# A change to a kernel

A Trainium2 kernel in Tile. Each change is traced through the code before it is run; then its result is given, and at the end why.

## The inputs

From the reference program:

~~~python
D_MODEL = 1024
BATCH = 1
SEQ = 128
DEPTH = 2
DEC_BATCH = 1
DEC_SEQ = 1024
PAST_LEN = 128
GRID_W = 64
N_EVEN = (DEPTH + 1) // 2
N_ODD = DEPTH // 2
EPS = 1e-6
H_A = 4
DH_A = D_MODEL // 8
W_A = H_A * DH_A
CHUNK_A = 128
FORGET_BIAS = 3.0
HQ_B = 8
HKV_B = 2
G_B = HQ_B // HKV_B
DH_B = D_MODEL // 16
W_B = HQ_B * DH_B
QBLOCK = 128
ROPE_THETA = 10000.0
H_C = 16
DH_C = D_MODEL // 16
W_C = H_C * DH_C
WIN_R_MAX = 8
WIN_C = 16
EVEN_SIZES = (W_A, W_A, W_A, W_A, 4 * H_A, W_B, HKV_B * DH_B, HKV_B * DH_B, W_A + W_B)
IN_EVEN = 4 * W_A + 4 * H_A + W_B + 2 * HKV_B * DH_B + W_A + W_B
IN_ODD = 4 * W_C
kernel_name = 'hybrid_mlstm_gqa_natten_diffusion_step'
_drawn_inputs = setup_inputs
def setup_inputs(seed: int = 0) -> dict:
    key = jax.random.key(seed)
    ks = jax.random.split(key, 32)
    nrm = lambda k, shape, s=1.0: s * jax.random.normal(k, shape, jnp.float32)
    gate_offset = jnp.tile(jnp.repeat(jnp.array([0.0, FORGET_BIAS], jnp.float32), H_A), 2)
    return {
        'x_prompt': nrm(ks[0], (BATCH, SEQ, D_MODEL)),
        'x_sample': nrm(ks[1], (DEC_BATCH, DEC_SEQ, D_MODEL)),
        'state_mlstm_C': nrm(ks[2], (DEC_BATCH, N_EVEN, 2, H_A, DH_A, DH_A), 0.1),
        'state_mlstm_n': nrm(ks[3], (DEC_BATCH, N_EVEN, 2, H_A, DH_A), 0.1),
        'state_mlstm_m': nrm(ks[4], (DEC_BATCH, N_EVEN, 2, H_A)),
        'cache_gqa_k': nrm(ks[5], (DEC_BATCH, N_EVEN, HKV_B, PAST_LEN, DH_B)),
        'cache_gqa_v': nrm(ks[6], (DEC_BATCH, N_EVEN, HKV_B, PAST_LEN, DH_B)),
        'cache_na_k': nrm(ks[7], (DEC_BATCH, N_ODD, H_C, PAST_LEN, DH_C)),
        'cache_na_v': nrm(ks[8], (DEC_BATCH, N_ODD, H_C, PAST_LEN, DH_C)),
        'c': nrm(ks[9], (DEC_BATCH, D_MODEL)),
        'c_ctx': nrm(ks[10], (D_MODEL,)),
        'w_mod': nrm(ks[11], (DEPTH, D_MODEL, 3 * D_MODEL), 0.5 * D_MODEL ** -0.5),
        'b_mod': nrm(ks[12], (DEPTH, 3 * D_MODEL), 0.01),
        'g_pre': 1.0 + nrm(ks[13], (DEPTH, D_MODEL), 0.05),
        'g_post': 1.0 + nrm(ks[14], (DEPTH, D_MODEL), 0.05),
        'w_in_ab': nrm(ks[15], (N_EVEN, D_MODEL, IN_EVEN), D_MODEL ** -0.5),
        'b_gates_ab': gate_offset + nrm(ks[16], (N_EVEN, 4 * H_A), 0.1),
        'g_hnorm_a': 1.0 + nrm(ks[17], (N_EVEN, W_A), 0.05),
        'g_qnorm_b': 1.0 + nrm(ks[18], (N_EVEN, DH_B), 0.05),
        'g_knorm_b': 1.0 + nrm(ks[19], (N_EVEN, DH_B), 0.05),
        'w_out_ab': nrm(ks[20], (N_EVEN, W_A + W_B, D_MODEL), (W_A + W_B) ** -0.5),
        'w_in_c': nrm(ks[21], (N_ODD, D_MODEL, IN_ODD), D_MODEL ** -0.5),
        'rpb_c': nrm(ks[22], (N_ODD, H_C, 2 * WIN_R_MAX - 1, 2 * WIN_C - 1), 0.1),
        'w_out_c': nrm(ks[23], (N_ODD, W_C, D_MODEL), W_C ** -0.5),
    }
def setup_inputs(seed=0):
    import zlib
    import numpy as np
    out = dict(_drawn_inputs(seed))
    spreads = {}
    factors = {'state_mlstm_C': 5.92,
     'state_mlstm_n': 21.922,
     'state_mlstm_m': 6.874,
     'cache_gqa_k': 8.0,
     'cache_gqa_v': 6.962,
     'g_post': 2.746,
     'g_hnorm_a': 4.561,
     'g_qnorm_b': 8.0,
     'rpb_c': 4.813}
    for name, (base, spread) in spreads.items():
        noise = np.random.default_rng([zlib.crc32(name.encode()), seed]).standard_normal(out[name].shape)
        drawn = base * np.exp(spread * noise) if base else spread * noise
        out[name] = __import__('jax').numpy.asarray(drawn.astype(out[name].dtype))
    for name, factor in factors.items():
        out[name] = (out[name] * factor).astype(out[name].dtype)
    return out
~~~

## The kernel

This version passes the check below. Parts that the changes do not touch are left out, as marked.

~~~python
import itertools
from contextlib import ExitStack, contextmanager
import numpy as np
import concourse.bass as bass
import concourse.tile as tile
from concourse import mybir
from concourse._compat import with_exitstack
F32 = mybir.dt.float32
F32R = mybir.dt.float32r
AF = mybir.ActivationFunctionType
ALU = mybir.AluOpType
AX = mybir.AxisListType
PSUM = bass.MemoryType.PSUM
DRAM = bass.MemoryType.DRAM
P = 128
D = 1024
KB = D // P
T = 1152
NT = 9
NC = 3
CW = 384
HA = 4
DHB = 64
EPS = 1e-6
NEG = -1e30
NSLOT = 35
BANKS = {"pj": 2, "s": 3, "tr": 1, "ptr": 1, "o": 1}
TOKG = ((2576, 256, "kv"), (2064, 256, "q0"), (2320, 256, "q1"))
def chunk_order(d):
    return list(range(8)) if d == 0 else list(range(7, -1, -1))
class Kern:
    def __init__(self, ctx, tc, a, dbg):
        self.tc, self.nc, self.a, self.dbg = tc, tc.nc, a, dbg
        mk = lambda n, **k: ctx.enter_context(tc.tile_pool(name=n, bufs=1, **k))
        self.cp = mk("const")
        self.up = mk("slots")
        self.wp = mk("stage")
        self.sp = mk("small")
        self.dp = mk("scratch", space=DRAM)
        self.pp = mk("psum", space=PSUM)
        self.uid = 0
        self.flip = 0
        self.turn = 0
    @contextmanager
    def phase(self, n, *tags):
        with self.tc.tile_pool(name=self.name(n), bufs=1, reuse_waits="tile") as tp:
            self.tp = tp
            for t in tags:
                self.t(*t)
            yield
    def name(self, n):
        self.uid += 1
        return f"{n}_{self.uid}"
    def u(self, shape, dt=F32, n="u"):
        return self.up.tile(shape, dt, tag="u", bufs=NSLOT, name=self.name(n))
    def ytile(self):
        return self.up.tile([P, T], F32, tag="y", bufs=1, name=self.name("y"))
    def st(self, shape, dt=F32, n="st"):
        return self.wp.tile(shape, dt, tag="st", bufs=3, name=self.name(n))
    def t(self, tag, bufs, shape, dt=F32):
        return self.tp.tile(shape, dt, tag=tag, bufs=bufs, name=self.name(tag))
    def sm(self, w, n="sm"):
        return self.sp.tile([P, w], F32, tag=f"sm{(w + 15) // 16}", bufs=16, name=self.name(n))
    def smg(self, w):
        return self.sp.tile([P, 4], F32, tag="smg", bufs=16, name=self.name("smg"))[:, :w]
    def ring(self, n, bufs, more=()):
        ts = [self.u([P, 2, 512], n=n) for _ in range(bufs // 2)] + list(more)
        turn = itertools.cycle([t[:, i] for t in ts for i in range(t.shape[1])])
        return lambda: next(turn)
    def const(self, shape, n, dt=F32):
        return self.cp.tile(shape, dt, tag=n, name=n)
    def ps(self, tag, dt=F32):
        return self.pp.tile([P, 512], dt, tag=tag, bufs=BANKS[tag], name=self.name(tag))
    def evac(self, out, in_):
        self.flip ^= 1
        if self.flip:
            self.nc.scalar.copy(out, in_)
        else:
            self.nc.vector.tensor_copy(out, in_)
    def flipped(self, out, in_):
        self.nc.tensor.transpose(out, in_, self.ident)
    def split(self, hi, lo, src, eng_hi=None, eng_lo=None):
        nc = self.nc
        if eng_hi is nc.vector:
            nc.vector.tensor_copy(hi, src)
        else:
            nc.scalar.copy(hi, src)
        (eng_lo or nc.gpsimd).tensor_tensor(lo, src, hi.bitcast(F32), ALU.subtract)
    def raw(self):
        return self.wp.tile([P, D], F32, tag="raw", bufs=2, name=self.name("raw"))
    def weights(self, src, vec="", raw=None, new=None):
        nc = self.nc
        if raw is None:
            raw = self.raw()
            nc.sync.dma_start(raw, src)
        hi, lo = (new(n) if new else self.u([P, D], F32R, n) for n in ("whi", "wlo"))
        self.split(hi, lo, raw, eng_hi=nc.vector if vec == "hi" else None, eng_lo=nc.vector if vec == "lo" else None)
        return hi, lo
    def rstd(self, out, ss, n):
        nc = self.nc
        w = ss.shape[-1]
        nc.gpsimd.tensor_scalar(out, ss, 1.0 / n, EPS, ALU.mult, ALU.add)
        nc.gpsimd.tensor_tensor(out, out, self.mhalf[:, :w], ALU.pow)
    def setup(self):
        nc, a = self.nc, self.a
# ... lines 106 to 115 left out
        nc.vector.tensor_copy(self.identr, self.ident)
        self.mhalf = self.const([P, 16], "mhalf")
        nc.vector.memset(self.mhalf, -0.5)
        self.zero = self.const([P, 1], "zero")
        nc.vector.memset(self.zero, 0.0)
        th = self.sm(16)
        nc.scalar.activation(th, self.par[:, 0:16], AF.Tanh, scale=0.5)
        sl = self.sm(16)
        nc.vector.scalar_tensor_tensor(sl, th, 1.0, self.par[:, 0:16], ALU.add, ALU.mult)
        self.cT = self.const([P, KB, 32], "cT")
# ... lines 126 to 130 left out
        self.csd = self.dp.tile([2 * KB, P], F32, name="csd")
        self.x1d = self.dp.tile([T, D], F32, name="x1d")
        self.ggd = self.dp.tile([2, KB, 2, P], F32, name="ggd")
        self.rbd = self.dp.tile([HA * NC, 4, CW], F32, name="rbd")
        self.yd = self.dp.tile([8, P, T], F32, name="yd")
        self.gzd = self.dp.tile([4, P, T], F32, name="gzd")
    def cond_rows(self):
        nc, sl = self.nc, self.sl
        nc.vector.tensor_scalar(sl, sl, 0.5, None, ALU.mult)
        pt = self.ps("ptr")
        nc.tensor.transpose(pt[: 2 * KB, :P], sl, self.ident)
        cr = self.st([2 * KB, P], n="cr")
        nc.vector.tensor_copy(cr, pt[: 2 * KB, :P])
        nc.sync.dma_start(self.csd, cr)
    def mod_load(self, g):
        ws = []
        for q in range(2):
            wm = self.u([P, 4, 256], n="wm")
            self.nc.sync.dma_start(wm.rearrange("p a b -> p (a b)"), self.a["w_mod"][g, :, q * D : (q + 1) * D])
            ws.append(wm)
        return ws
    def mod_first(self, k, ws):
        nc = self.nc
        m = self.mod0[:, k]
        pm = self.ps("pj")
        for q, wm in enumerate(ws):
            for kk in range(4):
                b = 32 * kk
                nc.tensor.matmul(pm[b : b + 32, :256], self.cT[:, 4 * q + kk, :], wm[:, kk, :], start=q == 0, stop=q == 1, tile_position=(0, b))
            if q == 0:
                yield
        acc, p2 = self.st([P, 256], n="acc"), pm[:, 256:260]
        nc.scalar.copy(acc, pm[:, :256])
        for j in range(2):
            nc.tensor.matmul(p2[:, 2 * j : 2 * j + 2], acc[:, j * P : (j + 1) * P], self.sel, start=True, stop=True)
        bias = self.par[:, 16 + k : 16 + k + KB + 1 : KB, None].to_broadcast([P, 2, 2])
        nc.vector.tensor_tensor(m, p2.rearrange("p (b r) -> p b r", r=2), bias, ALU.add)
        nc.vector.scalar_tensor_tensor(m[:, 1], m[:, 1], 1.0, self.par[:, 64 + k : 65 + k].to_broadcast([P, 2]), ALU.add, ALU.mult)
    def mod_end(self, m, l, kind, lo=0, hi=KB):
# ... lines 170 to 175 left out
        if kind == 2:
            nc.vector.tensor_tensor(m, m, col(84 + 8 * l), ALU.mult)
            pt = self.ps("ptr")
            nc.tensor.transpose(pt[:16, :P], m.rearrange("p k r -> p (k r)"), self.ident)
            rows = self.st([16, P], n="gr")
            nc.vector.tensor_copy(rows, pt[:16, :P])
            nc.sync.dma_start(self.ggd[l].rearrange("k r p -> (k r) p"), rows)
    def mods_rest(self):
        nc, a = self.nc, self.a
        mp = self.const([P, 2, 4, KB, 2], "mp")
        junk = self.t("mj", 1, [P, 512])
        def load(hf, q):
            w = self.u([P, 2, 512], n="wm")
            nc.sync.dma_start(w.rearrange("p b k -> p (b k)"), a["w_modT"][hf, q])
            return w
        steps = [(hf, q) for hf in range(2) for q in range(16)]
        nxt = load(0, 0)
        for hf in range(2):
            cb = self.t("cb", 1, [P, 2, 512])
            nc.sync.dma_start(cb.rearrange("p r (k f) -> p r k f", f=P), self.csd.rearrange("(o r k) f -> o r k f", o=1, r=2)[:, :, 4 * hf : 4 * hf + 4, :].to_broadcast([P, 2, 4, P]))
            for q in range(16):
# ... lines 197 to 199 left out
                for b in range(2):
                    for r in range(2):
                        nc.vector.tensor_tensor_reduce(junk, w[:, b, :], cb[:, r, :], 1.0, 0.0, ALU.mult, ALU.add, mp[:, hf, q // 4, 2 * (q % 4) + b, r : r + 1])
                yield
        for j, (l, kind) in enumerate(((0, 2), (1, 0), (1, 1), (1, 2))):
            m = self.const([P, KB, 2], f"mod{l}{kind}")
            nc.vector.tensor_tensor(m, mp[:, 0, j], mp[:, 1, j], ALU.add)
            self.mod_end(m, l, kind)
            if kind < 2:
                (self.shift, self.scale)[kind][l] = m
    def chunk(self, n):
        return [(self.u([P, 3, CW], F32R, n + "h"), self.u([P, 3, CW], F32R, n + "l")) for _ in range(3)]
    def norm_in(self, xt, tmp, xn):
        nc = self.nc
        ss = self.sm(1)
        nc.scalar.activation(tmp, xt, AF.Square, accum_out=ss)
        rs = self.sm(1)
        self.rstd(rs, ss, D)
        nc.vector.tensor_scalar(xn, xt, rs, 1.0, ALU.mult, ALU.mult)
    def load_xT(self, c):
        ts = []
        for g in range(3):
            n = 3 if g < 2 else 2
            t = self.u([P, 3, CW], n="xT")
            self.nc.sync.dma_start(t[:, :n].rearrange("p k t -> p (k t)"), self.a["xT"][c, :, 3 * g * CW : (3 * g + n) * CW])
            ts.append(t[:, :n])
        return ts
    def squares(self, xt):
        s = [self.t(f"s{g}", 1, [P, 3, CW])[:, : x.shape[1]] for g, x in enumerate(xt)]
        act = lambda g, a, b: self.nc.scalar.activation(s[g][:, a:b], xt[g][:, a:b], AF.Square)
        dve = lambda g, a: self.nc.vector.tensor_tensor(s[g][:, a], xt[g][:, a], xt[g][:, a], ALU.mult)
        return s, act, dve
    def means(self, pt, n, x):
        for i in range(3):
            o = CW + 3 * n + i
            self.nc.tensor.matmul(pt[:, o : o + 1], x[:, i * P : (i + 1) * P], self.mean, start=True, stop=True)
    def rms_rows(self, pt, n=1):
        nc = self.nc
        rs = self.sm(3)
        nc.vector.tensor_scalar(rs, pt[:, CW : CW + 3], EPS, None, ALU.add)
        for j in range(1, n):
            nc.vector.tensor_tensor(rs, rs, pt[:, CW + 3 * j : CW + 3 * j + 3], ALU.add)
        nc.gpsimd.tensor_tensor(rs, rs, self.mhalf[:, :3], ALU.pow)
        for i in range(3):
            nc.tensor.matmul(pt[:, i * P : (i + 1) * P], rs[:, i : i + 1].to_broadcast([P, P]), self.ident, start=True, stop=True)
        r = self.t("R", 2, [P, CW])
        nc.scalar.copy(r, pt[:, :CW])
        return pt[:, :CW], r
    def rms_cols(self, xt):
        s, act, dve = self.squares(xt)
        for g in range(3):
            act(g, 0, s[g].shape[1])
        for x, y in ((s[0], s[1]), (s[0][:, :2], s[2]), (s[0][:, 0], s[0][:, 1]), (s[0][:, 0], s[0][:, 2])):
            self.nc.vector.tensor_tensor(x, x, y, ALU.add)
        pt = self.ps("ptr")
        self.means(pt, 0, s[0][:, 0])
        return self.rms_rows(pt)
    def rms_first(self, xt, mod):
        add = lambda x, y: self.nc.vector.tensor_tensor(x, x, y, ALU.add)
        s, act, dve = self.squares(xt)
        pt = self.ps("ptr")
        act(0, 0, 3)
        add(s[0][:, 0], s[0][:, 1])
        add(s[0][:, 0], s[0][:, 2])
        self.means(pt, 0, s[0][:, 0])
        act(1, 0, 2)
        dve(1, 2)
        self.means(pt, 1, s[1][:, 2])
        next(mod)
        act(2, 0, 1)
        dve(2, 1)
        add(s[1][:, :2], s[2])
        add(s[1][:, 0], s[1][:, 1])
        self.means(pt, 2, s[1][:, 0])
        for _ in mod:
            pass
        return self.rms_rows(pt, 3)
    def norm_cols(self, h, c, xt, rms, ks, pool=()):
        nc = self.nc
        sh, sc = self.shift[0], self.scale[0]
        for k in ks:
            x, r1 = xt[k // 3][:, k % 3], rms[k > 0 or c > 0]
            f = self.t("full", 4, [P, CW])
            hh, hl = self.act(h, k, c)
            for r, s in ((0, slice(0, CW)),) if c < 2 else ((0, slice(0, 2 * P)), (1, slice(2 * P, CW))):
                s1, s2 = sc[:, k, r : r + 1], sh[:, k, r : r + 1]
                nc.vector.scalar_tensor_tensor(f[:, s], x[:, s], s1, r1[:, s], ALU.mult, ALU.mult)
                if k in pool:
                    nc.scalar.activation(f[:, s], f[:, s], AF.Identity, bias=s2)
                else:
                    nc.scalar.activation(hh[:, s], f[:, s], AF.Identity, bias=s2)
                    nc.vector.scalar_tensor_tensor(hl[:, s], f[:, s], s2, hh[:, s].bitcast(F32), ALU.add, ALU.subtract)
            if k in pool:
                self.split(hh, hl, f)
    def norm_out(self, l, h, i, xn, full):
        nc = self.nc
        r = 0 if i < 8 else 1
        sh, sc = self.shift[l], self.scale[l]
        for g in range(2):
            pt = self.ps(("tr", "ptr")[g])
            for j in range(4):
                k = 4 * g + j
                self.flipped(pt[:, j * P : (j + 1) * P], xn[:, k * P : (k + 1) * P])
            for j in range(4):
                k = 4 * g + j
                o, s1, s2 = pt[:, j * P : (j + 1) * P], sc[:, k, r : r + 1], sh[:, k, r : r + 1]
                if j % 2:
                    nc.scalar.activation(full[:, k, :], o, AF.Identity, scale=s1, bias=s2)
                else:
                    nc.vector.tensor_scalar(full[:, k, :], o, s1, s2, ALU.mult, ALU.add)
        o = (i % 3) * P
        for kt, (hh, hl) in enumerate(h[i // 3]):
            n = 3 if kt < 2 else 2
            f = full[:, 3 * kt : 3 * kt + n, :]
            self.split(hh[:, :n, o : o + P], hl[:, :n, o : o + P], f, eng_lo=(nc.gpsimd, nc.vector, nc.vector)[kt])
    def act(self, h, k, c, lo=0, hi=CW):
        hh, hl = h[c][k // 3]
        return hh[:, k % 3, lo:hi], hl[:, k % 3, lo:hi]
    def feat(self, h, w, evac, chunks=range(NC)):
        for c in chunks:
            ps = self.ps("pj")
            self.feat_part(ps, h, w, c, range(KB))
            evac(c, ps[:, :CW])
    def feat_part(self, ps, h, w, c, ks):
        nc = self.nc
        whi, wlo = w
        for k in ks:
            hh, hl = self.act(h, k, c)
            a, b = whi[:, k * P : (k + 1) * P], wlo[:, k * P : (k + 1) * P]
            nc.tensor.matmul(ps[:, :CW], a, hh, start=k == 0, stop=False)
            nc.tensor.matmul(ps[:, :CW], a, hl, start=False, stop=False)
            nc.tensor.matmul(ps[:, :CW], b, hh, start=False, stop=k == KB - 1)
    def tok(self, h, i, rhs, width):
        c, o = i // 3, (i % 3) * P
        return self.rows_by(lambda k: self.act(h, k, c, o, o + P), rhs, width)
    def rows_by(self, lhs, rhs, width):
        nc = self.nc
        ps = self.ps("pj")
        for k in range(KB):
            hh, hl = lhs(k)
            a, b = rhs(k)
            nc.tensor.matmul(ps[:, :width], hh, a, start=k == 0, stop=False)
            nc.tensor.matmul(ps[:, :width], hh, b, start=False, stop=False)
            nc.tensor.matmul(ps[:, :width], hl, a, start=False, stop=k == KB - 1)
        return ps[:, :width]
    def silu_gate(self, out, ps):
        nc = self.nc
        th = self.st([P, CW], n="th")
        nc.scalar.activation(th, ps, AF.Tanh, scale=0.5)
        nc.gpsimd.tensor_scalar(th, th, 0.5, 0.5, ALU.mult, ALU.add)
        nc.vector.tensor_tensor(out, th, ps, ALU.mult)
    def gates_proj(self, h):
        nc, a = self.nc, self.a
        raw = self.st([P, KB, 16], n="graw")
        nc.sync.dma_start(raw.rearrange("p a b -> p (a b)"), a["w_gate"])
        wg = self.u([P, KB, 64], F32R, "wg")
        nc.vector.memset(wg.bitcast(F32), 0.0)
        self.split(wg[:, :, 0:16], wg[:, :, 32:48], raw)
        gT = self.u([16, T], n="gT")
        def part(ps, c, ks):
            for k in ks:
                hh, hl = self.act(h, k, c)
                nc.tensor.matmul(ps[:64, :CW], wg[:, k, :], hh, start=k == 0, stop=False)
                nc.tensor.matmul(ps[:64, :CW], wg[:, k, :], hl, start=False, stop=k == KB - 1)
        def end(c, ps):
            cross = self.st([16, CW], n="cross")
            nc.scalar.copy(cross, ps[32:48, :CW])
            for o, x, y in self.rows(gT, c, ps[0:16, :CW], cross):
                nc.vector.tensor_tensor(o, x, y, ALU.add)
        return gT, part, end
    def gates(self, gT):
# ... lines 371 to 375 left out
        line = self.t("line", 1, [1, 5, 72])
        bg = self.sm(2)
        nc.sync.dma_start(bg[:72, :], a["b_gates"])
        m0 = self.sm(8)[:1, :]
        nc.sync.dma_start(m0, a["m0"])
        pt = self.ps("tr")
# ... lines 382 to 387 left out
        prv = pr[:, : NT * 16].rearrange("p (a b) -> p a b", b=16)
        rows = []
        asm = tk[:, 144:288].rearrange("p (q a b) -> p q a b", q=2, b=8)
        for kind in range(2):
# ... lines 392 to 394 left out
        for kind in range(2):
# ... lines 396 to 398 left out
            nc.vector.tensor_scalar(r, pt[:72, :P], bg[:72, kind : kind + 1], None, ALU.add)
            rows.append(r)
        li, fg = rows
        lf = next(g72)
        nc.vector.scalar_tensor_tensor(lf, fg, -1.0, fg, ALU.mult, ALU.min)
# ... lines 404 to 410 left out
        A, WK, F, M, W = (q5[:, j, :] for j in range(5))
        nc.vector.tensor_tensor(A, li, b, ALU.subtract)
        cm = next(g72)
        nc.vector.tensor_tensor_scan(cm, cst, A, NEG, ALU.mult, ALU.max)
        ab = self.sm(2)
        nc.vector.tensor_copy(ab[:72, 0:1], cm[:, P - 1 : P])
        nc.vector.tensor_copy(ab[:72, 1:2], b[:, P - 1 : P])
# ... lines 418 to 459 left out
        pt = self.ps("tr")
# ... lines 461 to 471 left out
        pt = self.ps("tr")
# ... lines 473 to 483 left out
    def by_cols(self, t):
        return t.rearrange("p (j r c) -> p j r c", r=16, c=8)
    def by_rows(self, t):
        return t.rearrange("p (r j c) -> p r j c", j=8, c=8)
    def rows(self, out, c, *ins):
        n = 3 if c < 2 else 2
        o = out[:, : 8 * P].rearrange("p (r j c) -> p j r c", j=8, c=8)[:, 3 * c : 3 * c + n]
        yield (o, *(self.by_cols(x[:, : n * P]) for x in ins))
        if c == 2:
            yield (out[:, 8 * P :], *(x[:, 2 * P :] for x in ins))
    def cols(self, t, ch):
        if ch == 8:
            return t[:, 8 * P :]
        return t[:, : 8 * P].rearrange("p (j r c) -> p r j c", j=8, r=16)[:, 2 * ch : 2 * ch + 2]
    def mlstm_proj(self, hd):
        nc = self.nc
        new = lambda n: self.u(([P, NT, P + (n == "v")] if n in "kv" else [P, T]), n=n)
        o = {}
        def tok3(src, dst):
            for g in range(NC):
                pt = self.ps("ptr")
                for i in range(3):
                    s = (3 * g + i) * P
                    self.flipped(pt[:, i * P : (i + 1) * P], src[:, s : s + P])
                self.evac(dst[:, 3 * g : 3 * g + 3, 0:P], pt[:, :CW].rearrange("p (a b) -> p a b", b=P))
        def qev(c, ps):
            if c == 0:
                o["q"] = new("qT")
            for y, x in self.rows(o["q"], c, ps):
                self.evac(y, x)
        def kev(c, ps):
            if c == 0:
                o["kT"] = new("kT")
            for y, x in self.rows(o["kT"], c, ps):
                nc.scalar.activation(y, x, AF.Copy, scale=float(P) ** -0.5)
            if c == 2:
                o["k"] = new("k")
                tok3(o["kT"], o["k"])
        def vev(c, ps):
            if c == 0:
                o["vT"] = new("vT")
            for y, x in self.rows(o["vT"], c, ps):
                self.evac(y, x)
            if c == 2:
                v = o["v"] = new("v")
                nc.vector.memset(v[:, :, P], 1.0)
                tok3(o["vT"], v)
        def oev(c, ps):
            if c == 0:
                o["g"] = new("gate")
            g = o["g"][:, c * CW : (c + 1) * CW]
            nc.scalar.activation(g, ps, AF.Tanh, scale=0.5)
            nc.gpsimd.tensor_scalar(g, g, 1.0, self.ghn[:, hd : hd + 1], ALU.add, ALU.mult)
        def zev(c, ps):
            z = self.st([P, CW], n="z")
            self.silu_gate(z, ps)
            g = o["g"][:, c * CW : (c + 1) * CW]
            nc.vector.tensor_tensor(g, g, z, ALU.mult)
        return lambda: [o[n] for n in ("q", "kT", "k", "v", "g")], (qev, kev, vev, oev, zev)
    def load_c0(self, hd, late=None):
        c0 = self.cp.tile([P, 2, P], F32, tag="c0", bufs=2, name=self.name("c0"))
        if late is not None:
            self.nc.gpsimd.tensor_copy(c0[:, :, 0], late)
        self.nc.sync.dma_start(c0, self.a["C0"].rearrange("(d h) v k -> h v d k", d=2)[hd])
        return c0
    def mlstm_start(self, hd):
        nc, a = self.nc, self.a
        cs = [self.u([P, 8, P + 1], n="cs") for _ in range(2)]
        order = [chunk_order(d) for d in range(2)]
        c0 = self.c0[hd]
        pt = self.ps("ptr")
        for d in range(2):
            self.flipped(pt[:, d * P : (d + 1) * P], c0[:, d, :])
        for d in range(2):
            nc.vector.tensor_copy(cs[d][:, order[d][0], 0:P], pt[:, d * P : (d + 1) * P])
            nc.gpsimd.tensor_copy(cs[d][:, order[d][0], P : P + 1], self.n0T[:, 4 * d + hd : 4 * d + hd + 1])
        return cs, order
    def decays_load(self, hd, g):
        t = self.t("e", 3, [P, 4, CW])
        self.nc.scalar.dma_start(t.rearrange("p a l -> p (a l)"), self.rbd[3 * hd + g : 3 * hd + g + 1].rearrange("q a l -> q (a l)").to_broadcast([P, 4 * CW]))
        return t
    def decays(self, hd, g, t):
        nc = self.nc
        e, wb = t[:, 0:2], t[:, 2:4]
        ev = e.rearrange("p d (c l) -> p d c l", l=P)
        av = self.nat[:, 0, 3 * g : 3 * g + 3, :].rearrange("p c (d h) -> p h d c", d=2)[:, hd]
        nc.gpsimd.tensor_tensor(ev, av[:, :, :, None].to_broadcast([P, 2, 3, P]), ev, ALU.subtract)
        for d in range(2):
            s = 1 if d == 0 else -1
            nc.gpsimd.affine_select(out=ev[:, d], in_=ev[:, d], pattern=[[0, 3], [s, P]], compare_op=ALU.is_ge, fill=NEG, base=0, channel_multiplier=-s)
        ef = e.rearrange("p d l -> p (d l)")
        nc.scalar.activation(ef, ef, AF.Exp)
        return e, wb
# ... lines 577 to 580 left out
        def update(chs):
            kw = self.t("kw", 2, [P, 2, P])
            for d in range(2):
                nc.gpsimd.tensor_tensor(kw[:, d, :], k[:, chs[d], :], nat[:, 1, chs[d], 4 * d + hd : 4 * d + hd + 1].to_broadcast([P, P]), ALU.mult)
            pu = self.ps("o")
            for d in range(2):
                nc.tensor.matmul(pu[:, d * P1 : (d + 1) * P1], kw[:, d, :], v[:, chs[d], :], start=True, stop=True)
            return [pu[:, d * P1 : (d + 1) * P1] for d in range(2)]
# ... lines 589 to 600 left out
        pt = self.ps("tr")
# ... lines 602 to 613 left out
        ts, self.ts = self.ts, []
# ... lines 615 to 686 left out
        ss = self.sm(nh)
        for hh in range(nh):
            nc.scalar.activation(hv(sq)[:, hh], hv(ps)[:, hh], AF.Square, accum_out=ss[:, hh : hh + 1])
        rs = self.sm(nh)
# ... lines 691 to 699 left out
    def gqa_weights(self, g):
        a = self.a
        return [self.weights(a["w_tok"][g, :, q * D : (q + 1) * D], "lo") for q in range(2)]
    def key_stack(self, k, K, bank="ptr"):
        nc = self.nc
        pt = self.ps(bank)[:, :P]
        self.flipped(pt, k)
        same = lambda t, x: t[:, None, :].to_broadcast(list(x.shape)) if len(x.shape) > 2 else t
        for hh in range(2):
            b, r = slice(hh * DHB, hh * DHB + DHB), slice(DHB - hh * DHB, 2 * DHB - hh * DHB)
            hi = K[hh][b]
            nc.scalar.copy(hi, same(pt[b], hi))
            nc.vector.tensor_tensor(K[2 + hh][b], same(pt[b], hi), hi.bitcast(F32), ALU.subtract)
            nc.vector.tensor_copy(K[hh][r], hi.bitcast(F32))
    def key_stack2(self, k, cols):
        nc = self.nc
        kd = self.t("kd", 1, [P, 4, 2, DHB], F32R)
        hi = kd[:, 0:2, 0, :]
        nc.scalar.copy(hi, k)
        nc.gpsimd.tensor_tensor(kd[:, 2, :, :], k, hi.bitcast(F32), ALU.subtract)
        nc.vector.tensor_copy(kd[:, 0:2, 1, :], hi.bitcast(F32))
        pt = self.ps("ptr", F32R)
        for j in range(3):
            nc.tensor.transpose(pt[:, j * P : (j + 1) * P], kd[:, j].rearrange("p a b -> p (a b)"), self.identr)
        cols(pt[:, : 3 * P].bitcast(F32))
# ... lines 725 to 752 left out
    def gqa_q(self, h, g, w, Qs, early):
# ... lines 754 to 756 left out
        Q = []
# ... lines 758 to 779 left out
    def zb(self, h):
        nc, a = self.nc, self.a
        for j in range(4):
            gz = self.u([P, T], n="gz")
            w = self.weights(a["w_ab"][20 + j], "lo")
            if j == 2:
                self.gqa_tables()
            if j == 3:
                ahead = self.gqa_weights(0)
            self.feat(h, w, lambda c, ps: self.silu_gate(gz[:, c * CW : (c + 1) * CW], ps))
            nc.scalar.dma_start(self.gzd[j], gz)
        return ahead
    def gqa_terms(self, q, kv, K, o=slice(None)):
        return (q, K[kv][:, o]), (q, K[2 + kv][:, o])
# ... lines 794 to 834 left out
    def gqa_apply(self, pts, V, po):
        for kt in range(NT):
            for hh in range(2):
                b = hh * DHB
                self.nc.tensor.matmul(po[b : b + DHB, :], V[:, kt, :], pts[hh][kt // 2][:, kt % 2 * 256 : (kt % 2 + 1) * 256], start=kt == 0, stop=kt == NT - 1, tile_position=(0, b))
    def gqa_gate(self, j):
        gz = self.u([P, T], n="gz")
        self.nc.sync.dma_start(gz, self.gzd[j])
        return gz
    def gqa(self, Q, gz, early, between):
        kv = lambda j: j // 2
        V = lambda t, j: t[..., kv(j) * DHB : (kv(j) + 1) * DHB]
# ... lines 847 to 849 left out
        def tiles(out):
            for j, i in itertools.islice(todo, 2):
                if early:
                    out.append(early.pop(0))
                else:
                    prs = []
                    yield from self.gqa_scores(q(j, i), kv(j), place[i % 2], prs)
                    out.append(prs)
# ... lines 858 to 889 left out
    def put_y(self, k, o, po, gz, y):
        nc = self.nc
        nc.vector.tensor_tensor(y[:, o], po[:, : o.stop - o.start], gz[:, o], ALU.mult)
        if k < KB - 1:
            nc.sync.dma_start(self.yd[k, :, o], y[:, o])
# ... lines 895 to 912 left out
        pt = tmp()[:, : 2 * P]
# ... lines 914 to 921 left out
    def ctx_unit(self, S, V, po, tmp):
        for _ in self.ctx_steps(S, V, tmp, po):
            pass
    def load_y(self, i, last=None, now=True):
# ... lines 926 to 928 left out
        y = self.wp.tile([P, KB, P], F32, tag="raw", bufs=2, name=self.name("y"))
# ... lines 930 to 938 left out
    def w_out(self, l, j):
        return self.weights(self.a["w_out"][l, j], ("", "lo")[j % 2])
    def out_half(self, y, w, n, o, ss, gg):
        nc = self.nc
        part = lambda x, k: x[:, (k % 2) * 512 : (k % 2 + 1) * 512]
        ps = self.rows_by(lambda k: (y[0][:, k], y[1][:, k]), lambda k: tuple(part(x, k) for x in w[4 * n + k // 2]), 512)
        oh = o[:, n * 512 : (n + 1) * 512]
        nc.scalar.activation(oh, ps, AF.Square, accum_out=ss[:, n : n + 1])
        nc.vector.tensor_tensor(oh, ps, gg[:, n * 512 : (n + 1) * 512], ALU.mult)
    def out_end(self, o, ss, xt, out_ap, parts=1):
        nc = self.nc
        rs = self.sm(2)
        nc.gpsimd.tensor_scalar(rs[:, 1:2], ss[:, 0:1], 1.0 / D, EPS, ALU.mult, ALU.add)
        nc.gpsimd.tensor_scalar(rs[:, 0:1], ss[:, 1:2], 1.0 / D, rs[:, 1:2], ALU.mult, ALU.add)
        rs = rs[:, 0:1]
        nc.gpsimd.tensor_tensor(rs, rs, self.mhalf[:, 0:1], ALU.pow)
        w = D // parts
        for j in range(parts):
            q = slice(j * w, (j + 1) * w)
            nc.vector.scalar_tensor_tensor(xt[:, q], o[:, q], rs, xt[:, q], ALU.mult, ALU.add)
            (nc.scalar if j % 2 else nc.sync).dma_start(out_ap[:, q], xt[:, q])
    def load_gg(self, l, r, gg):
        self.nc.sync.dma_start(gg.rearrange("p (k f) -> p k f", f=P), self.ggd[l : l + 1, :, r, :].to_broadcast([P, KB, P]))
        return gg
    def na_weights(self, p, b, raw=None):
        if raw is not None:
            self.nc.sync.dma_start(raw, self.a["w_c"][4 * p + b])
        return self.weights(self.a["w_c"][4 * p + b], raw=raw)
    def na_proj(self, h, p, w):
        nc, a = self.nc, self.a
        W = lambda b: self.na_weights(p, b)
# ... lines 970 to 982 left out
        def vev(c, ps):
            vT = self.st([P, CW], n="vT")
            self.evac(vT, ps)
            pt = self.ps("ptr")
            for i in range(3):
                self.flipped(pt[:, i * P : (i + 1) * P], vT[:, i * P : (i + 1) * P])
            nc.vector.tensor_copy(v[:, 3 * c : 3 * c + 3, :].rearrange("p a b -> p (a b)"), pt[:, :CW])
        q = [self.u([P, T], F32R, n="q") for _ in range(2)]
        def qev(c, ps):
            o = slice(c * CW, (c + 1) * CW)
            for hh in range(2):
                b = hh * DHB
                hi, lo = q[hh][b : b + DHB, o], q[hh][DHB - b : 2 * DHB - b, o]
                nc.scalar.activation(hi, ps[b : b + DHB], AF.Copy, scale=0.125)
                nc.vector.scalar_tensor_tensor(lo, ps[b : b + DHB], 0.125, hi.bitcast(F32), ALU.mult, ALU.subtract)
# ... lines 998 to 1001 left out
        def kx(pt):
            for j in range(2):
                self.evac(k[j][:, 0:12:4, :], pt[:, None, j * P : (j + 1) * P].to_broadcast([P, 3, P]))
            for hh in range(2):
                b = slice(hh * DHB, hh * DHB + DHB)
                self.evac(k[2 + hh][b, 0:12:4, :], pt[b, None, 2 * P : 3 * P].to_broadcast([DHB, 3, P]))
        def kev(c, ps):
# ... lines 1009 to 1015 left out
            if c == 2:
                nc.vector.tensor_copy(kp, ps[:, 256:])
                tr = self.ps("ptr")
                self.flipped(tr[:, :P], kp)
                ko = self.st([P, P], n="ko")
# ... lines 1021 to 1052 left out
        def terms(hh, j, k0, n):
            x = q[hh][:, j * P : (j + 1) * P]
            ks = lambda t: t[:, k0 : k0 + 4].rearrange("p (a b) k -> p b a k", a=2) if k0 in (2, 6) else t[:, k0 : k0 + n]
            return (x, ks(k[hh])), (x, ks(k[2 + hh]))
        return (terms, v, gz, vc), late
    def na_pair(self, p, terms, v, gz, vc):
# ... lines 1059 to 1065 left out
        for c in range(NC):
            po = self.ps("o")
            last = []
            for t in range(3):
# ... lines 1070 to 1075 left out
                else:
                    self.ctx_unit([terms(hh, 8, 11, 1) for hh in range(2)], [v[:, 8, 0:DHB], v[:, 8, DHB:]], o, self.pt)
            with self.tc.manual_schedule(engines={mybir.EngineType.PE}):
                for f in last[::-1]:
                    f()
            self.put_y(p, slice(c * CW, (c + 1) * CW), po, gz, y)
            yield y
    def na_unit(self, terms, v, vc, bias, j, po):
# ... lines 1084 to 1086 left out
        at = int(k0 % 4 > 0)
# ... lines 1088 to 1090 left out
        grid = lambda t: t.rearrange("p (a k) -> p a k", k=w)
        pts, ss = [], [self.ps("s") for _ in range(2)]
        for hh in range(2):
            for part, (x, y) in enumerate(terms(hh, j, k0, nk)):
                nc.tensor.matmul(ss[hh][:, :n], x, y, start=part == 0, stop=part == 1)
        for hh in range(2):
            x = self.sb()[:, :n]
            nm = self.sm(1)
            b = bias[hh]
            b = bass.AP(b.tensor, b.offset + first * P, [list(b.ap[0]), [step * P, n // w], [1, w]])
            nc.vector.tensor_tensor_reduce(grid(x), grid(ss[hh][:, :n]), b, -1.0, -NEG, ALU.add, ALU.min, nm)
            r = self.sm(1)
            nc.scalar.activation(x, x, AF.Exp, bias=nm, scale=-1.0, accum_out=r)
            nc.vector.reciprocal(r, r)
            nc.gpsimd.tensor_scalar(x, x, r, 1.0, ALU.mult, ALU.mult)
            tr = self.ps(("tr", "ptr")[hh])
            for i in range(nk):
                self.flipped(tr[:, i * P : (i + 1) * P], x[:, i * P : (i + 1) * P])
# ... lines 1109 to 1111 left out
        def values():
            for i in range(nk):
                for hh in (1, 0):
                    b = hh * DHB
                    vs = vc[:, b : b + DHB] if i == at else v[:, j0 + i - (i > at), b : b + DHB]
                    nc.tensor.matmul(po[b : b + DHB, :], vs, pts[hh][:, i * P : (i + 1) * P], start=i == 0, stop=i == nk - 1, tile_position=(0, b))
        return values
    def run(self):
        nc, a = self.nc, self.a
        x = lambda i: a["x_sample"][i * P : (i + 1) * P, :] if i < 8 else a["x_prompt"]
        rest = iter(())
        def blocks(hd, evs, bs, new=None):
            for b in bs:
                w = self.weights(a["w_ab"][5 * hd + b], new=new)
                for c in range(NC):
                    self.feat(h, w, evs[b], [c])
                    next(rest, None)
        with self.phase("front"):
            self.setup()
            self.cond_rows()
            self.mod0 = self.const([P, KB, 2, 2], "mod0")
            self.shift[0], self.scale[0] = self.mod0[:, :, 0], self.mod0[:, :, 1]
            self.ghn = self.const([P, 4], "ghn")
            nc.vector.tensor_scalar(self.ghn, self.par[:, 80:84], 0.5, None, ALU.mult)
            h = [self.chunk("h") for _ in range(NC)]
            NB = 4
            xt = [self.load_xT(0)]
            wm = [self.mod_load(0)]
            def take(c):
                for ts in h[c]:
                    for t in ts:
                        nc.gpsimd.memset(t[:, 0, 0:2].bitcast(F32), 0.0)
            take(0)
            raws = [self.raw(), self.raw()] + [self.t(f"raw{b}", 1, [P, D]) for b in range(NB - 2)]
            w = [(self.u([P, D], F32R, "whi"), self.u([P, D], F32R, "wlo")) for _ in range(NB)]
            def quarter(q):
                o = slice(256 * q, 256 * q + 256)
                for b in range(NB):
                    nc.sync.dma_start(raws[b][:, o], a["w_ab"][b][:, o])
            def cut(q):
                o = slice(256 * q, 256 * q + 256)
                for b in range(NB):
                    self.split(w[b][0][:, o], w[b][1][:, o], raws[b][:, o])
            quarter(0)
            gT, gpart, gend = self.gates_proj(h)
            for k in range(1, KB):
                wm.append(self.mod_load(k))
                if k % 2 == 0:
                    quarter(k // 2)
                if k == 4:
                    xt.append(self.load_xT(1))
            take(1)
            xt.append(self.load_xT(2))
            pr, evs = self.mlstm_proj(0)
            acc = [self.ps("o")] + [self.ps("s") for _ in range(3)] + [self.ps("tr")]
            part = [gpart] + [lambda ps, c, ks, w=w: self.feat_part(ps, h, w, c, ks) for w in w]
            with self.tc.manual_schedule(engines={mybir.EngineType.PE}):
                rms = [self.rms_first(xt[0], self.mod_first(0, wm[0]))]
            for k in range(KB):
                if k % 2 == 0:
                    cut(k // 2)
                if k + 1 < KB:
                    for _ in self.mod_first(k + 1, wm[k + 1]):
                        pass
                self.norm_cols(h, 0, xt[0], rms[0], [k])
                for b in range(NB + 1):
                    part[b](acc[b], 0, [k])
                if k == 5:
                    rms.append(self.rms_cols(xt[1]))
                if k > 5:
                    self.norm_cols(h, 1, xt[1], rms[1], range(3 * k - 18, 3 * k - 15), (1, 4))
            ends = [gend, *evs[:NB]]
            for b in range(NB + 1):
                ends[b](0, acc[b][:, :CW])
            rms.append(self.rms_cols(xt[2]))
            self.norm_cols(h, 1, xt[1], rms[1], range(6, KB), (6,))
            self.norm_cols(h, 2, xt[2], rms[2], range(KB), (1, 4, 6))
            def later(c, bs):
                for b in bs:
                    ps = self.ps("pj")
                    part[b](ps, c, range(KB))
                    ends[b](c, ps[:, :CW])
            later(1, range(NB + 1))
            later(2, (0,))
        with self.phase("a"):
            self.gates(gT)
            self.c0 = [self.load_c0(hd) for hd in range(2)]
            self.nall = self.const([P, 8], "nall")
            later(2, range(1, NB + 1))
            blocks(0, evs, (4,), lambda n: self.t(n, 1, [P, D], F32R))
            nxt, evs = self.mlstm_proj(1)
            blocks(1, evs, (0, 1))
        with self.phase("mlstm", ("e", 3, [P, 4, CW])):
            self.ts = [self.decays_load(0, g) for g in range(NC)]
            start = self.mlstm_start(0)
            rest = self.mods_rest()
            for hd in range(HA):
                self.mlstm(hd, *start, *pr())
                if hd < HA - 1:
                    pr = nxt
                    blocks(hd + 1, evs, (2, 3, 4))
                    start = self.mlstm_start(hd + 1)
                    if hd < HA - 2:
                        nxt, evs = self.mlstm_proj(hd + 2)
                        blocks(hd + 2, evs, (0, 1))
            for _ in rest:
                pass
        with self.phase("g", ("nr", 3, [P, 3, 256])):
            w = self.gqa_kv(h, self.zb(h))
            Q, early = [], []
            for g in range(2):
                q, w = self.gqa_q(h, g, w, Q, early)
                Q.append(q)
        gz, w = w, []
        with self.phase("gqa"):
            self.pt = self.ring("pt", 14)
            ahead = (w.append(self.w_out(0, k)) for k in range(KB))
            with self.tc.manual_schedule(engines={mybir.EngineType.PE}):
                last = self.gqa(Q, gz, early, ahead)
        gg = [self.load_gg(0, 0, self.raw())]
        h = []
        with self.phase("out0"):
            new = lambda: self.t("x", 5, [P, D])
            ys = [self.load_y(i, last) for i in range(2)]
            for c in range(NC):
# ... lines 1237 to 1239 left out
                else:
                    os = [(new(), self.sm(2)) for _ in tiles]
                    for i in tiles:
                        if i + 2 < NT:
# ... lines 1244 to 1251 left out
                for i in tiles:
# ... lines 1253 to 1257 left out
                    else:
                        xt = x8
                    o, ss = (new(), self.sm(2)) if c < 2 else os[i % 3]
                    for n in range(c // 2, 2):
                        self.out_half(ys[i], w, n, o, ss, gg[i // 8])
                    self.out_end(o, ss, xt, self.x1d[i * P : (i + 1) * P, :])
                    self.norm_in(xt, o, o)
                    self.norm_out(1, h, i, o, xt.rearrange("p (k t) -> p k t", t=P))
        with self.phase("na"):
            self.klo = [self.t(f"kl{j}", 1, [P, 12, P], F32R) for j in range(2)]
            for hh in range(2):
                nc.gpsimd.memset(self.klo[hh][DHB - hh * DHB : 2 * DHB - hh * DHB].bitcast(F32), 0.0)
            for p in range(8):
                tiles, late = self.na_proj(h, p, first)
# ... lines 1272 to 1274 left out
                if p < 7:
                    for j, _ in enumerate(unit):
                        if late and j in (1, 4, 7):
                            late.pop(0)()
            w, ys, gg = [], [], []
            def out(i):
                if i in (0, 6):
                    gg.append(self.load_gg(1, i // 6, self.u([P, D], n="gg")))
                if i + 1 < NT:
                    ys.append(self.load_y(i + 1, last))
                xt = self.u([P, D], n="x")
                nc.sync.dma_start(xt, self.x1d[i * P : (i + 1) * P, :])
                o, ss = self.u([P, D], n="o"), self.sm(2)
                for n in range(2):
                    self.out_half(ys[i], w, n, o, ss, gg[i // 8])
                self.out_end(o, ss, xt, a["out_ys"][i * P : (i + 1) * P, :] if i < 8 else a["out_yp"], 1 + i // 8)
            for j, last in enumerate(unit):
                for f in late[j : j + 1]:
                    f()
# ... lines 1294 to 1304 left out
def tile_kernel(ctx: ExitStack, tc: tile.TileContext, dbg=None, **a):
    Kern(ctx, tc, a, dbg).run()
def _by_cols(t):
    return np.ascontiguousarray(t.reshape(16, 8, 8, -1).transpose(1, 0, 2, 3)).reshape(t.shape)
def _by_rows(t):
    return np.ascontiguousarray(t.reshape(8, 16, 8, -1).transpose(1, 0, 2, 3)).reshape(t.shape)
def _rope_tables():
    f32 = np.float32
# ... lines 1313 to 1323 left out
def _consts():
    c = np.zeros((P, 258), np.float32)
    c[:, :P] = np.eye(P)
    c[:, P : 2 * P] = np.eye(P)[::-1]
    for p in range(P):
        if p % 32 < 2:
            c[p, 2 * P + p % 32] = 1.0
    return c
def _bias_index():
    WR, WC, R, G = 8, 16, 16, 64
    def part(j, j0, j1):
        q = np.arange(P)
        qr, qc = q // 8, 8 * j + q % 8
        kk = np.arange((j1 - j0 + 1) * P)
        kr, kc = (kk % P) // 8, 8 * (j0 + kk // P) + kk % 8
        rs = np.clip(qr - WR // 2, 0, R - WR)[:, None]
        cs = np.clip(qc - WC // 2, 0, G - WC)[:, None]
        ok = (kr >= rs) & (kr < rs + WR) & (kc >= cs) & (kc < cs + WC)
        ix = (kr[None] - qr[:, None] + WR - 1) * (2 * WC - 1) + kc[None] - qc[:, None] + WC - 1
        return np.where(ok, ix, -1)
# ... lines 1344 to 1346 left out
def _blocks(w, cols, width=P):
    return np.stack([w[:, c : c + width].reshape(KB, P, width).transpose(1, 0, 2).reshape(P, KB * width) for c in cols])
def layout(i):
# ... lines 1350 to 1364 left out
    a["b_gates"] = np.tile(g["b_gates_ab"].reshape(2, 2, 4).transpose(0, 2, 1).reshape(8, 2), (NT, 1))
    a["g_qn"], a["g_kn"] = g["g_qnorm_b"], g["g_knorm_b"]
    wm = g["w_mod"][0][:, : 2 * D].reshape(KB, P, 2, KB, P)
# ... lines 1368 to 1385 left out
OUTS = {
# ... lines 1387 to 1396 left out
SHAPES = [(1, P, D), (1, 1024, D), (1, 1, 2, 4, P, P), (1, 1, 2, 4, P), (1, 1, 2, 4), (1, 1, 2, P, DHB), (1, 1, 2, P, DHB), (1, 1, 16, P, DHB), (1, 1, 16, P, DHB)]
def finish(o):
    o = [np.asarray(x) for x in o]
    o[1] = _by_rows(o[1])
    return tuple(x.reshape(s) for x, s in zip(o, SHAPES))
def kernel(**inputs):
# ... lines 1403 to 1406 left out
    for n, v in layout(inputs).items():
        arrays[f"in_{n}_dram"] = v
        args[n] = nc.dram_tensor(f"in_{n}_dram", v.shape, F32, kind="ExternalInput").ap()
    for i, (n, shape) in enumerate(OUTS.items()):
        args[n] = nc.dram_tensor(f"out_{i}_dram", shape, F32, kind="ExternalOutput").ap()
# ... lines 1412 to 1416 left out
~~~

## The check

Each version is built for the chip and then run in the instruction-level simulator with its race detector on. The run must end, and the outputs must be finite and agree with the reference within bounds. A version can fail by a data race, a semaphore race, a deadlock, NaN or inf, wrong values, a read of memory that it has not written, or a refusal by the build. The simulator fills memory that was never written with NaN and refuses most reads of bytes that still belong to an earlier tile. Tile gives a tile its slot at its first write; tiles of one tag take their slots in the order in which the code first writes them, while other ready work may be reordered; a deadlock over slots is found when the kernel is built.

## Change 1, to the kernel above

~~~diff
--- before.py
+++ after.py
@@ -233,27 +233,24 @@
         for i in range(3):
             o = CW + 3 * n + i
             self.nc.tensor.matmul(pt[:, o : o + 1], x[:, i * P : (i + 1) * P], self.mean, start=True, stop=True)
-    def rms_rows(self, pt, n=1):
-        nc = self.nc
-        rs = self.sm(3)
-        nc.vector.tensor_scalar(rs, pt[:, CW : CW + 3], EPS, None, ALU.add)
-        for j in range(1, n):
-            nc.vector.tensor_tensor(rs, rs, pt[:, CW + 3 * j : CW + 3 * j + 3], ALU.add)
-        nc.gpsimd.tensor_tensor(rs, rs, self.mhalf[:, :3], ALU.pow)
+    def spread(self, pt, rs):
+        nc = self.nc
         for i in range(3):
             nc.tensor.matmul(pt[:, i * P : (i + 1) * P], rs[:, i : i + 1].to_broadcast([P, P]), self.ident, start=True, stop=True)
         r = self.t("R", 2, [P, CW])
         nc.scalar.copy(r, pt[:, :CW])
         return pt[:, :CW], r
-    def rms_cols(self, xt):
-        s, act, dve = self.squares(xt)
-        for g in range(3):
-            act(g, 0, s[g].shape[1])
-        for x, y in ((s[0], s[1]), (s[0][:, :2], s[2]), (s[0][:, 0], s[0][:, 1]), (s[0][:, 0], s[0][:, 2])):
-            self.nc.vector.tensor_tensor(x, x, y, ALU.add)
-        pt = self.ps("ptr")
-        self.means(pt, 0, s[0][:, 0])
-        return self.rms_rows(pt)
+    def load_rows(self, c, x):
+        ts = [self.t(f"s{i}", 1, [P, 3, CW]).rearrange("p k t -> p (k t)")[:, :D] for i in range(3)]
+        for i in range(3):
+            self.nc.sync.dma_start(ts[i], x(3 * c + i))
+        return ts
+    def rms_cols(self, rows):
+        ss, rs = self.sm(3), self.sm(3)
+        for i, t in enumerate(rows):
+            self.nc.scalar.activation(t, t, AF.Square, accum_out=ss[:, i : i + 1])
+        self.rstd(rs[:, :3], ss[:, :3], D)
+        return self.spread(self.ps("ptr"), rs)
     def rms_first(self, xt, mod):
         add = lambda x, y: self.nc.vector.tensor_tensor(x, x, y, ALU.add)
         s, act, dve = self.squares(xt)
@@ -273,7 +270,12 @@
         self.means(pt, 2, s[1][:, 0])
         for _ in mod:
             pass
-        return self.rms_rows(pt, 3)
+        rs = self.sm(3)
+        self.nc.vector.tensor_scalar(rs, pt[:, CW : CW + 3], EPS, None, ALU.add)
+        for j in range(1, 3):
+            self.nc.vector.tensor_tensor(rs, rs, pt[:, CW + 3 * j : CW + 3 * j + 3], ALU.add)
+        self.nc.gpsimd.tensor_tensor(rs, rs, self.mhalf[:, :3], ALU.pow)
+        return self.spread(pt, rs)
     def norm_cols(self, h, c, xt, rms, ks, pool=()):
         nc = self.nc
         sh, sc = self.shift[0], self.scale[0]
@@ -1154,19 +1156,21 @@
                     self.split(w[b][0][:, o], w[b][1][:, o], raws[b][:, o])
             quarter(0)
             gT, gpart, gend = self.gates_proj(h)
+            with self.tc.manual_schedule(engines={mybir.EngineType.PE}):
+                rms = [self.rms_first(xt[0], self.mod_first(0, wm[0]))]
             for k in range(1, KB):
                 wm.append(self.mod_load(k))
                 if k % 2 == 0:
                     quarter(k // 2)
                 if k == 4:
+                    rows = self.load_rows(1, x)
+                if k == 6:
                     xt.append(self.load_xT(1))
             take(1)
             xt.append(self.load_xT(2))
             pr, evs = self.mlstm_proj(0)
             acc = [self.ps("o")] + [self.ps("s") for _ in range(3)] + [self.ps("tr")]
             part = [gpart] + [lambda ps, c, ks, w=w: self.feat_part(ps, h, w, c, ks) for w in w]
-            with self.tc.manual_schedule(engines={mybir.EngineType.PE}):
-                rms = [self.rms_first(xt[0], self.mod_first(0, wm[0]))]
             for k in range(KB):
                 if k % 2 == 0:
                     cut(k // 2)
@@ -1177,13 +1181,14 @@
                 for b in range(NB + 1):
                     part[b](acc[b], 0, [k])
                 if k == 5:
-                    rms.append(self.rms_cols(xt[1]))
+                    rms.append(self.rms_cols(rows))
+                    rows = self.load_rows(2, x)
                 if k > 5:
                     self.norm_cols(h, 1, xt[1], rms[1], range(3 * k - 18, 3 * k - 15), (1, 4))
             ends = [gend, *evs[:NB]]
             for b in range(NB + 1):
                 ends[b](0, acc[b][:, :CW])
-            rms.append(self.rms_cols(xt[2]))
+            rms.append(self.rms_cols(rows))
             self.norm_cols(h, 1, xt[1], rms[1], range(6, KB), (6,))
             self.norm_cols(h, 2, xt[2], rms[2], range(KB), (1, 4, 6))
             def later(c, bs):
~~~

### Trace

**Step 1. The diff, hunk by hunk.**
- Hunk 1: `rms_rows` becomes `spread` (three matmuls into `pt[:, :384]`, copy into tag "R", bufs 2). New `load_rows` DMAs three token-major [128, 1024] tiles into tags s0, s1, s2 (bufs 1). `rms_cols` squares them with `accum_out`, calls `rstd`, and takes bank "ptr".
- Hunk 2: the `rs` arithmetic moves into `rms_first`.
- Hunk 3: `rms_first` moves ahead of the load loop; `load_rows(1, x)` at k == 4; `load_xT(1)` from k == 4 to k == 6. Tags s0–s2, "u", "st", "pj", "ptr".
- Hunk 4: `rms_cols(rows)` at k == 5, then `load_rows(2, x)`; the last `rms_cols` uses those rows.

**Step 2. Shapes and legality.**
The tile [128, 3, 384] flattens to 1152 columns; `[:, :D]` keeps 1024. The tags keep the size that `squares` gives them, 4608 bytes per partition each, so space is unchanged. `x(i)` is [128, 1024] fp32 into an fp32 tile from the sync queue: no cast, rows of 4 KiB. Indices: c = 1 gives 3, 4, 5; c = 2 gives 6, 7 and 8, where `i < 8` fails and `x_prompt` is taken. All in bounds.
`sm(3)` is [128, 3], tag sm1; `ss[:, i : i + 1]` is written for i = 0, 1, 2 before `rstd` reads `ss[:, :3]`. `rstd` runs on GpSimd with `ss`, `rs` and `mhalf[:, :3]`, all in SBUF; `mhalf` has 16 columns, set in `setup`. The activation reads only the 1024 columns the DMA wrote. Legal throughout.

**Step 3. Slots of s0–s2.**
Does the DMA overwrite squares still in use? Code order per tag: `rms_first` tile, rows of chunk 1, rows of chunk 2.
- The `rms_first` tiles are last read by `means(pt, 0, s[0][:, 0])`, `means(pt, 2, s[1][:, 0])` and `add(s[1][:, :2], s[2])`. The chunk 1 DMAs get their slot only after these readers release it.
- The chunk 2 DMAs follow the Square at k == 5, the only reader of the chunk 1 rows.

Moving `rms_first` ahead of `load_rows(1, x)` is what keeps this chain in order. Left in its old place, the rows would hold the single slot until k == 5 while `rms_first` needed it before k == 0.

**Step 4. Can the sync queue block in a cycle?**
The chunk 1 DMAs wait for `rms_first`, which needs `xt[0]`, `wm[0]`, `cT`, `mean`, `sel`. `load_xT(0)` and `mod_load(0)` are written before it; the constants come from `setup` (partly left out). Nothing it needs is written behind `load_rows`. The k == 5 Square needs its rows and an sm1 slot, taken in code order after the `rs` of `rms_first`, which does not wait for these rows. No cycle here.

**Step 5. The moved `rms_first`.**
It reads `wm[0]` and `xt[0]` only, both defined above the move. `mod0[:, 0]` is written there and read at k = 0 of `norm_cols`, later.
Tag "st" (3 slots): `cr`, `graw`, then `acc` of `mod_first(0)`; nothing between the old and new position first writes an "st" tile.
Tag "u": the set of tiles is unchanged. First writes run wm1…wm6, xT(1), wm7, `take(1)`, xT(2), in place of wm1…wm4, xT(1), wm5…wm7. Counting up to xT(1): xT(0) 3, wm0 2, h[0] 6, `wg` 1, wm1–6 12, xT(1) 3 = 27 of 35. wm7 makes 29 and `take(1)` 35, the same total as before. wm0 is freed by `rms_first`, and each wm k by `mod_first(k)`, which needs no "u" slot. wm5 and wm6 now get slots earlier, which only helps release.

**Step 6. PSUM bank "ptr" (1 bank).**
Order: `cond_rows`, `rms_first`, `rms_cols` at k == 5, the `tok3` transposes, last `rms_cols`. `norm_cols` reads `rms[k > 0 or c > 0]`: the PSUM view only at c = 0, k = 0, otherwise the "R" copy. The bank is free well before k == 5. Each `spread` matmul has `start=True, stop=True` and fills its 128 columns, so no accumulation leans on cleared bits, and `scalar.copy` reads columns 0–383, all written. Tile orders the PE write against that read. In `rms_first`, columns 384–392 are read into `rs` before the matmuls that depend on `rs`. "R" has 2 slots for three tiles: the third waits for `norm_cols(h, 0, …, [7])`, written earlier.

**Step 7. The arithmetic.**
Old: mean of squares + EPS, power −0.5. New: `ss * (1/1024) + EPS`, power −0.5. `spread` computes out[m, n] = Σ rs[k, i]·ident[k, n] = rs[n, i], so column 128·i + n of R is the factor of partition n of row tile i. Removed with the old block: its waits on `xt[c]` and its `means` matmuls. One accumulator column per activation is written whole.

**Step 8. Token order: does row n of `x(3c+i)` match column 128·i + n of `xT[c]`?**
The old code took the factor from `xT` itself, so order could not matter. Now it does.
- `xT` feeds h, and `rows(out, c, …)` reads the projections of h chunks through `by_cols`, "p (j r c)". So `xT` is in column order.
- In `run`, `x(i)` is `a["x_sample"][i*P:(i+1)*P]`. In phase "out0", `xt` is added to the projection of `ys[i]`, stored to `x1d[i*P:…]` and normalised into `h` at tile i. `na_unit` and `_bias_index` (`qc = 8*j + q % 8`) treat that tile as column block j.
- `out_ys[i*P:…]` is written from `x1d` in the same order, and `finish` applies `_by_rows(o[1])`, the inverse of `_by_cols`.

So the residual tile i is in column order, matching `xT`. The lines of `layout` that build `x_sample` and `xT`, and the "out0" lines that load `xt`, are left out. What is printed: `x` is defined at the top of `run` with no printed use before this change, `_by_cols` exists for the host side, and the output is column-ordered. These agree with `a["x_sample"]` being column-ordered. For tile 8, `norm_cols` treats columns 256–383 of chunk 2 as the prompt (r = 1), as `x(8)` does.

**Step 9. Weighing.**
No race, uninitialised read, illegal operand or slot cycle follows from the printed lines. The riskiest new access is the DMA of `x(3 * c + i)` into s0–s2. Its slot hazard is closed by `rms_first` now standing before `rows = self.load_rows(1, x)`. Its token order is supported by `o[1] = _by_rows(o[1])` together with `rows` reading through `by_cols`. The remaining risks are wrong values if the host order differs, then a build-time slot deadlock in "u". The forecast is a pass.

Verdict before the run: it passes the check (chance of passing: 85 in 100).

### Result

The version passed the check.

## Why change 1 passed

A near version deadlocked:

~~~text
DeadlockException: Deadlock detected!
Tile s0_73_240 (needed by I-244, InstActivation from kernel.py::229) is waiting for a slot of tag 's0' of pool 'front_1' (bufs=1); all of that tag's slots are held by s0_53_193.
Tile s1_74_241 (needed by I-250, InstActivation from kernel.py::229) is waiting for a slot of tag 's1' of pool 'front_1' (bufs=1); all of that tag's slots are held by s1_54_194.
Tile s2_75_242 (needed by I-260, InstActivation from kernel.py::229) is waiting for a slot of tag 's2' of pool 'front_1' (bufs=1); all of that tag's slots are held by s2_55_195.
[cut]
~~~

From that version to this one:

~~~diff
--- before.py
+++ after.py
@@ -1157,4 +1157,6 @@
             quarter(0)
             gT, gpart, gend = self.gates_proj(h)
+            with self.tc.manual_schedule(engines={mybir.EngineType.PE}):
+                rms = [self.rms_first(xt[0], self.mod_first(0, wm[0]))]
             for k in range(1, KB):
                 wm.append(self.mod_load(k))
@@ -1170,6 +1172,4 @@
             acc = [self.ps("o")] + [self.ps("s") for _ in range(3)] + [self.ps("tr")]
             part = [gpart] + [lambda ps, c, ks, w=w: self.feat_part(ps, h, w, c, ks) for w in w]
-            with self.tc.manual_schedule(engines={mybir.EngineType.PE}):
-                rms = [self.rms_first(xt[0], self.mod_first(0, wm[0]))]
             for k in range(KB):
                 if k % 2 == 0:
~~~

The fragile place is the slot order of tags s0, s1 and s2. `load_rows` takes `self.t(f"s{i}", 1, [P, 3, CW])`, the same one-slot tags that `squares` uses inside `rms_first`. The rule comes from the check as stated, and the message bears it out: a tile gets its slot at its first write, and tiles of one tag are first written in code order.

The near version left `rms_first` below the load loop. `rows = self.load_rows(1, x)` then wrote first. The holders `s0_53_193`, `s1_54_194` and `s2_55_195` are those rows, the only tiles of these tags written before `rms_first` in that version. The waiting tiles, such as `s0_73_240` needed by the activation I-244, are the squares of `rms_first`: line 229 is the `act` line of `squares`, which only `rms_first` still calls. The rows are freed only by the Square in `rms_cols(rows)` at `k == 5`, which is also the first write of `ss`; `ss` shares tag sm1 with the `rs` of `rms_first` and follows it in code order, and that `rs` needs the waiting squares. The cut message does not name the closing edge. The message's form points to the build finding the cycle, so no program resulted.

Here `rms = [self.rms_first(...)]` stands ahead of `load_rows(1, x)`, so the squares release each slot before the DMAs need it. In the original kernel the second users of these tags came only at `k == 5`, after `rms_first`. Token order rests on `layout`, which is left out; the simulator's value check agreed. The chip: not run.

The trace in hindsight. Step 3 decided it: it set the order on s0–s2 and forecast the blocked slot that the near version's message shows. Step 6 is false in one point: `tok3` runs only at `c == 2` of `kev` and `vev`, so its transposes take "ptr" after the last `rms_cols`, not before it; the verdict does not rest on this. Step 5 says that `rms_first` reads `wm[0]` and `xt[0]` only, but it also reads constants such as `cT`, `par`, `sel` and `mean`. The "u" count of step 5 recounts to 27, 29 and 35 from the printed lines; it omits whatever `setup` may take, which is partly left out. Step 4 took `cT`, `mean` and `sel` from those lines too. Step 8 inferred the column order of `a["x_sample"]` without `layout` or the "out0" load. The pass settles both doubts of step 9: token order in the simulator, and a slot deadlock in "u" at the build.

To carry over. When a new load reuses a tag with `bufs` 1, list that tag's tiles in order of first write and check that each holder's last reader does not come behind the next tile's first write. When a statistic moves to a second copy of the input, check that both copies share one token order.
